# A change to a kernel

A Trainium2 kernel in Tile for eight cores. Each change is traced through the code before it is run; then its result is given, and at the end why.

## The inputs

From the reference program:

~~~python
D_MODEL = 1024
BATCH = 1
SEQ = 256
DEPTH = 1
DEC_BATCH = 1
DEC_SEQ = 2048
PAST_LEN = 128
EPS = 1e-6
POOL_WINDOWS = (2, 4, 8, 16)
POOL_GROUPS = len(POOL_WINDOWS)
POOL_WIDTH = D_MODEL
POOL_GDIM = POOL_WIDTH // POOL_GROUPS
FOUR_GROUPS = 4
FOUR_WIDTH = D_MODEL // 2
FOUR_GDIM = FOUR_WIDTH // FOUR_GROUPS
ATTN_HEADS = 4
ATTN_WIDTH = D_MODEL // 2
HEAD_DIM = ATTN_WIDTH // ATTN_HEADS
N_MEM = 256
N_BRANCH = 3
IN_SPLITS = (POOL_WIDTH, POOL_WIDTH, FOUR_WIDTH, FOUR_WIDTH, ATTN_WIDTH, ATTN_WIDTH, N_BRANCH * D_MODEL)
IN_WIDTH = sum(IN_SPLITS)
kernel_name = "gated_pool_fourier_memxattn_encoder"
_drawn_inputs = setup_float32
def setup_float32(seed: int = 0) -> dict:
    key = jax.random.key(0)
    ks = jax.random.split(key, 20)
    f32 = jnp.float32
    nrm = lambda k, shp, s: jax.random.normal(k, shp, f32) * s
    return {
        'x_prompt': nrm(ks[0], (BATCH, SEQ, D_MODEL), 1.0),
        'x_sample': nrm(ks[1], (DEC_BATCH, DEC_SEQ, D_MODEL), 1.0),
        'mem_prompt': nrm(ks[2], (BATCH, N_MEM, D_MODEL), 1.0),
        'mem_sample': nrm(ks[3], (DEC_BATCH, N_MEM, D_MODEL), 1.0),
        'norm_in': 1.0 + nrm(ks[4], (DEPTH, D_MODEL), 0.05),
        'norm_mem': 1.0 + nrm(ks[5], (DEPTH, D_MODEL), 0.05),
        'w_in': nrm(ks[6], (DEPTH, D_MODEL, IN_WIDTH), D_MODEL ** -0.5),
        'w_pool_grp': nrm(ks[7], (DEPTH, POOL_GROUPS, POOL_GDIM, POOL_GDIM), POOL_GDIM ** -0.5),
        'pool_scale': 1.0 + nrm(ks[8], (DEPTH, POOL_WIDTH), 0.05),
        'w_four_grp': nrm(ks[9], (DEPTH, FOUR_GROUPS, FOUR_GDIM, FOUR_GDIM), FOUR_GDIM ** -0.5),
        'w_kv': nrm(ks[10], (DEPTH, D_MODEL, 2 * ATTN_WIDTH), D_MODEL ** -0.5),
        'w_pool_out': nrm(ks[11], (DEPTH, POOL_WIDTH, D_MODEL), POOL_WIDTH ** -0.5),
        'w_four_out': nrm(ks[12], (DEPTH, FOUR_WIDTH, D_MODEL), FOUR_WIDTH ** -0.5),
        'w_attn_out': nrm(ks[13], (DEPTH, ATTN_WIDTH, D_MODEL), ATTN_WIDTH ** -0.5),
        'b_gate': nrm(ks[14], (DEPTH, N_BRANCH * D_MODEL), 0.1),
        'w_o': nrm(ks[15], (DEPTH, D_MODEL, D_MODEL), D_MODEL ** -0.5),
        'norm_f': 1.0 + nrm(ks[16], (D_MODEL,), 0.05),
    }
def setup_float32(seed=0):
    import zlib
    import numpy as np
    out = dict(_drawn_inputs(seed))
    spreads = {}
    factors = {'norm_mem': 8.0, 'pool_scale': 4.466, 'b_gate': 4.364}
    for name, (base, spread) in spreads.items():
        noise = np.random.default_rng([zlib.crc32(name.encode()), seed]).standard_normal(out[name].shape)
        drawn = base * np.exp(spread * noise) if base else spread * noise
        out[name] = __import__('jax').numpy.asarray(drawn.astype(out[name].dtype))
    for name, factor in factors.items():
        out[name] = (out[name] * factor).astype(out[name].dtype)
    return out
def setup_inputs():
    return {k: jnp.asarray(v).astype(jnp.bfloat16) for k, v in setup_float32(0).items()}
~~~

## The kernel

This version passes the check below.

~~~python
from contextlib import ExitStack
import numpy as np
import ml_dtypes
import concourse.bass as bass
from concourse import mybir
from concourse.expressions import smax, smin
from concourse.libnrt import PhysicalAddress, logical_to_physical_core_id
from concourse.replica_groups import get_dma_mask_from_physical
BF = mybir.dt.bfloat16
F32 = mybir.dt.float32
ALU = mybir.AluOpType
ACT = mybir.ActivationFunctionType
AX = mybir.AxisListType
GROUPS = [list(range(8))]
NP_BF = ml_dtypes.bfloat16
EPS = 1e-6
WIN = (2, 4, 8, 16)
CA, CP, CB = 0, 128, 160
NT = 288
def input_shard_spec():
    s = ("core_a", "core_b", "hbm")
    return {"mem_prompt": (None, s, None), "mem_sample": (None, s, None)}
def _bases(r):
    return 64 * r, 1024 + 64 * r, 960 - 64 * r, 1984 - 64 * r
HALO = {(0, 0): 0, (1, 0): 9, (2, 1): 18, (3, 1): 26, (0, 1): 34, (1, 1): 42, (2, 0): 50, (3, 0): 58}
def _selection_tables():
    out = np.zeros((8, 116, 116), np.float32)
    for r in range(8):
        for s, b in enumerate(_bases(r)):
            for h, (first, load) in enumerate(((b - 8, max(b - 8, 0)), (b + 64, min(b + 64, 2040)))):
                for c in range(8):
                    if 0 <= first + c < 2048:
                        out[r, HALO[s, h] + first + c - load, 16 * s + 8 * h + c] = 1
        base = min(max(32 * r - 8, 0), 208)
        for c in range(48):
            t = 32 * r - 8 + c
            if 0 <= t < 256:
                out[r, 66 + t - base, 64 + c] = 1
        n0, n1 = (8 if r else 0), 17
        if r:
            terms = ((n0, (1, 1, 1, 1)), (HALO[3, 1], (1, 1, -1, -1)), (HALO[2, 1], (1, -1, -1, 1)), (n1, (1, -1, 1, -1)))
        else:
            terms = ((n0, (1, 1, 0, 0)), (n1, (1, -1, 0, 0)), (114, (0, 0, 1, 1)), (115, (0, 0, 1, -1)))
        for row, signs in terms:
            out[r, row, 112:116] = signs
    return out.astype(NP_BF)
def _pair_table():
    p = np.arange(128)
    return np.concatenate([(p[:, None] % n == p[None, :] % n).astype(np.float32) for n in (64, 32)], axis=1)
def _dft_tables():
    S = 2048
    sc = 0.5 / np.sqrt(S * 128.0)
    n = (64 * np.arange(8)[:, None, None] + 16 * np.arange(4)[None, None, :] + np.arange(16)[None, :, None]).reshape(128, 4)
    out = np.zeros((8, 128, 4, 260), np.float32)
    alt = np.zeros((8, 128, 66), np.float32)
    for r in range(8):
        f = np.array([64 * r, 960 - 64 * r])
        ev = (f[:, None] + 2 * np.arange(33)).reshape(-1)
        od = (f[:, None] + 2 * np.arange(32) + 1).reshape(-1)
        o = 0
        for fn in (np.cos, np.sin):
            for k in (ev, od):
                out[r, :, :, o:o + len(k)] = fn(2 * np.pi * ((n[..., None] * k) % S) / S) * sc
                o += len(k)
        out[r, 0, 0, 196:260] = np.where(od % 4 == 1, sc, -sc)
        alt[r, 0] = np.where(ev % 4 == 0, sc, -sc)
    SP = 256
    scp = 0.5 / np.sqrt(SP * 128.0)
    tp = np.zeros((8, 128, 2, 64), np.float32)
    R, q = np.meshgrid(np.arange(8), np.arange(16), indexing="ij")
    for r in range(8):
        s = 32 * r + np.arange(32)
        for i in range(2):
            tok = (32 * R + 16 * i + q).reshape(-1)
            ang = 2 * np.pi * ((tok[:, None] * s[None, :]) % SP) / SP
            tp[r, :, i, :32] = np.cos(ang) * scp
            tp[r, :, i, 32:] = np.sin(ang) * scp
    return out.astype(NP_BF), alt.astype(NP_BF), tp.astype(NP_BF)
def _channel_table():
    k = np.arange(128)
    ang = 2 * np.pi * ((k[:, None] * k[None, :]) % 128) / 128
    return np.concatenate([np.cos(ang), np.sin(ang)], axis=1).astype(NP_BF)
def _edge_table():
    out = np.zeros((8, 4, 32), np.float32)
    for r in range(8):
        t = np.concatenate([64 * r + np.arange(8), 2040 - 64 * r + np.arange(8), 32 * r + np.arange(8), 32 * r + 24 + np.arange(8)])
        S = np.repeat([2048, 256], 16)
        for g, w in enumerate(WIN):
            out[r, g] = w / (np.minimum(t + w // 2, S) - np.maximum(t - w // 2, 0))
    return out
def kernel(tc, ins, outs):
    nc = tc.nc
    PEe, DV, AC, PO, SY = nc.tensor, nc.vector, nc.scalar, nc.gpsimd, nc.sync
    ORDERED = {mybir.EngineType.PE, mybir.EngineType.Activation, mybir.EngineType.DVE}
    selt = nc.inline_tensor(_selection_tables(), name="c_sel")
    dft, alt, dftp = _dft_tables()
    dftt = nc.inline_tensor(dft, name="c_dft")
    altt = nc.inline_tensor(alt, name="c_alt")
    dftpt = nc.inline_tensor(dftp, name="c_dftp")
    chant = nc.inline_tensor(_channel_table(), name="c_chan")
    edget = nc.inline_tensor(_edge_table(), name="c_edge")
    identt = nc.inline_tensor(np.eye(128, dtype=np.float32).astype(NP_BF), name="c_ident")
    pairt = nc.inline_tensor(_pair_table(), name="c_pair")
    xs_in, xp_in = ins["x_sample"], ins["x_prompt"]
    w_in = ins["w_in"]
    with ExitStack() as es:
        cst = es.enter_context(tc.sbuf_pool(name="cst", bufs=1))
        wr = es.enter_context(tc.sbuf_pool(name="wr", bufs=8))
        act = es.enter_context(tc.sbuf_pool(name="act", bufs=1))
        tmp = es.enter_context(tc.sbuf_pool(name="tmp", bufs=3))
        early_stack = ExitStack()
        ear = early_stack.enter_context(tc.sbuf_pool(name="early", bufs=1))
        psp = es.enter_context(tc.psum_pool(name="ps", bufs=8))
        def ps(dt=F32):
            return psp.tile([128, 512 if dt == F32 else 1024], dt, tag="ps", name="ps")
        def wslot():
            return wr.tile([128, 8, 512], BF, tag="w", name="w")
        def wtile(src, nk=8, after=None):
            t = wslot()
            v = t[:] if nk == 8 else t[:].rearrange("p k n -> p (k n)").rearrange("p (k n) -> p k n", k=nk)
            return behind(SY.dma_start(out=v, in_=src.rearrange("(k p) n -> p k n", p=128)), after, v)
        def behind(d, after, v=None):
            if after is not None:
                tc.add_manual_dep(d.ins, after.ins.name, mybir.DependencyInfo(mybir.DependencyClass.Sync, mybir.DependencyReason.DATA),
                                  reason="load behind the exchange")
            return v
        def win(c, after=None):
            return wtile(w_in[0, :, c * 512:(c + 1) * 512], after=after)
        xA = ear.tile([128, 1024], BF, name="xA")
        xB = ear.tile([128, 1024], BF, name="xB")
        xH = ear.tile([116, 1024], BF, name="xH")
        xP = ear.tile([128, 256], BF, name="xP")
        mem = ear.tile([128, 1024], BF, name="mem")
        sel = ear.tile([116, 116], BF, name="sel")
        ident = cst.tile([128, 128], BF, name="ident")
        vrow = ear.tile([128, 128], BF, name="vrow")
        epst = cst.tile([128, 1], F32, name="epst")
        warm = ear.tile([128, 128], BF, name="warm")
        sq0 = cst.tile([128, 1], F32, name="sq0")
        DV.memset(epst[:], EPS)
        DV.memset(warm[:], 0.0)
        DV.memset(vrow[:], 0.0)
        DV.memset(mem[64:128, :], 0.0)
        eps4 = cst.tile([128, 1], F32, name="eps4")
        DV.memset(eps4[:], 4 * EPS)
        mhalf = cst.tile([128, 1], F32, name="mhalf")
        DV.memset(mhalf[:], -0.5)
        w_pg0 = wslot()
        v_pg0 = w_in[0, :, 1024:1536].rearrange("(k p) n -> p k n", p=128)
        pid = SY.partition_id()
        AC.dma_start(out=w_pg0[:, 0:2, :], in_=v_pg0[:, 0:2, :])
        AC.dma_start(out=vrow[0:8, :], in_=ins["norm_in"][0, :].rearrange("(k p) -> k p", p=128))
        AC.activation(sq0[:], epst[:], ACT.Sqrt)
        xv = xs_in[0].rearrange("(s n) c -> s n c", s=2)
        SY.dma_start(out=xA[:], in_=xv[:, bass.ds(pid * 64, 64), :])
        SY.dma_start(out=xB[:], in_=xv[:, bass.ds(960 - pid * 64, 64), :])
        SY.dma_start(out=xP[:], in_=xp_in[0, bass.ds(pid * 32, 32), :].rearrange("r (h c) -> h r c", h=4))
        PO.dma_start(out=ident[:], in_=identt[:, :])
        pr = ear.tile([128, 128], F32, name="pr")
        PO.dma_start(out=pr[:], in_=pairt[:, 128:256])
        for k in (2, 5):
            SY.dma_start(out=w_pg0[:, k:k + 3, :], in_=v_pg0[:, k:k + 3, :])
        w_pg1 = wslot()
        w_pg = [w_pg0, w_pg1]
        for k in (0, 4):
            SY.dma_start(out=w_pg1[:, k:k + 4, :], in_=w_in[0, :, 1536:2048].rearrange("(k p) n -> p k n", p=128)[:, k:k + 4, :])
        for a, n, b in ((0, 9, smax(pid * 64 - 8, 0)), (9, 9, 1016 + pid * 64), (18, 8, 1024 - pid * 64), (26, 8, smin(2048 - pid * 64, 2040))):
            SY.dma_start(out=xH[a:a + n, :], in_=xs_in[0, bass.ds(b, n), :])
        PO.dma_start(out=xH[114:116, :], in_=xv[:, 512:513, :])
        ppid = PO.partition_id()
        for a, b in ((34, ppid * 64 + 64), (50, 952 - ppid * 64)):
            PO.dma_start(out=xH[a:a + 16, :], in_=xv[:, bass.ds(b, 8), :])
        PO.dma_start(out=xH[66:114, :], in_=xp_in[0, bass.ds(smin(smax(ppid * 32 - 8, 0), 208), 48), :])
        for nm, a, b in (("norm_mem", 8, 16), ("pool_scale", 16, 24), ("b_gate", 24, 48)):
            PO.dma_start(out=vrow[a:b, :], in_=ins[nm][0, :].rearrange("(k p) -> k p", p=128))
        w_q = win(6)
        SY.dma_start(out=sel[:], in_=selt[bass.ds(pid, 1), :, :].rearrange("o p c -> (o p) c"))
        SY.dma_start(out=mem[0:32, :], in_=ins["mem_prompt"][0, :, :])
        SY.dma_start(out=mem[32:64, :], in_=ins["mem_sample"][0, :, :])
        edge = ear.tile([128, 4, 32], F32, name="edge")
        SY.dma_start(out=edge[:], in_=edget[bass.ds(pid, 1), :, :].rearrange("o g t -> (o g t)").partition_broadcast(128))
        w_ag = win(7)
        w_fv = win(4)
        w_k = wtile(ins["w_kv"][0, :, 0:512])
        w_v = wtile(ins["w_kv"][0, :, 512:1024])
        w_pv = [win(0), win(1)]
        w_fg = win(5)
        w_mg = [win(8)]
        wg = ear.tile([128, 4, 2, 256], BF, name="wg")
        SY.dma_start(out=wg[:], in_=ins["w_pool_grp"][0].rearrange("g (i p) d -> p g i d", p=128))
        wfg = ear.tile([128, 4, 128], BF, name="wfg")
        SY.dma_start(out=wfg[:], in_=ins["w_four_grp"][0].rearrange("g p d -> p g d"))
        chan = ear.tile([128, 256], BF, name="chan")
        DT = ear.tile([128, 4, 260], BF, name="DT")
        AT = ear.tile([128, 66], BF, name="AT")
        TP = ear.tile([128, 2, 64], BF, name="TP")
        startup = tc.manual_schedule(engines=ORDERED)
        startup.__enter__()
        tA = [ps(), ps()]
        tR = [ps(), ps(), None]
        first = [ps(), ps(), ps(), ps()]
        def warm_up(n):
            for i in range(n):
                PEe.matmul(first[3][:], lhsT=warm[:], rhs=warm[:].unsqueeze(1).to_broadcast([128, 4, 128]), start=True, stop=True)
        warm_up(9)
        def square_sums(src, T, nm, n=512, between=None):
            qa, r = (ear.tile([T, 1], F32, name=f"q{i}{nm}") for i in range(2))
            ja = tmp.tile([128, 1024], BF, tag="ja", name="ja", bufs=3)
            if n:
                AC.activation(ja[0:T, 0:n], src[:, 0:n], ACT.Square, scale=1.0 / 32, accum_out=qa[:])
            if n == 1024:
                return qa, None, r
            qb = ear.tile([T, 1], F32, name=f"q2{nm}")
            DV.scalar_tensor_tensor(ja[0:T, n:1024], src[:, n:1024], 1.0 / 1024, src[:, n:1024], op0=ALU.mult, op1=ALU.mult,
                                    accum_out=qb[:])
            if between:
                between()
            DV.tensor_scalar(qb[:], qb[:], EPS, None, op0=ALU.add)
            return qa, qb, r
        def root(q, T):
            AC.activation(q[2][:], q[0][:], ACT.Sqrt, bias=(epst[0:T, :] if q[1] is None else q[1][:]))
        def pool_root(q, T, nm):
            r = ear.tile([T, 1], F32, name="rp" + nm)
            PO.tensor_scalar(q[0][:], q[0][:], EPS, None, op0=ALU.add)
            PO.tensor_tensor(r[:], q[0][:], mhalf[0:T, :], op=ALU.pow)
            return r
        def scale_rows(src, q):
            DV.reciprocal(q[2][:], q[2][:])
            DV.tensor_scalar(src[:], src[:], q[2][:], None, op0=ALU.mult)
        vec = cst.tile([128, 8], F32, name="vec")
        xt = act.tile([128, 8, NT], BF, name="xt")
        xh = ear.tile([128, 8, 116], BF, name="xh")
        xs = ear.tile([128, 8, 368], BF, name="xs")
        def transposes(src, d, n):
            ts = []
            for h in range(2):
                t = ps()
                for kk in range(4):
                    k = 4 * h + kk
                    PEe.matmul(t[:, kk * n:(kk + 1) * n], lhsT=src[:, k * 128:(k + 1) * 128], rhs=d, start=True, stop=True)
                ts.append(t[:, 0:4 * n].rearrange("p (k c) -> p k c", k=4))
            return ts
        R0, RN = CP, NT - CP
        def diag(r, nm):
            d = ear.tile([128, 128], BF, name="d" + nm)
            DV.tensor_scalar(d[:], ident[:], r[:], None, op0=ALU.mult)
            return d
        def evac(k, t, c0, n, act):
            if act:
                AC.activation(xt[:, k, c0:c0 + n], t, ACT.Copy, scale=vec[:, k:k + 1])
            else:
                DV.tensor_scalar(xt[:, k, c0:c0 + n], t, vec[:, k:k + 1], None, op0=ALU.mult)
        def first_tiles(ks, c0, n):
            for k in ks:
                for m, t in enumerate(first):
                    PEe.matmul(t[:, c0:c0 + n], lhsT=w_pg[0][:, k, m * 128:(m + 1) * 128], rhs=xt[:, k, c0:c0 + n], start=k == 0, stop=k == 7)
        def rest(k):
            bank, o = (k % 2, k // 2) if k < 6 else (2, k - 6)
            return tR[bank][:, o * RN:(o + 1) * RN]
        def transpose_rest(ks):
            for k in ks:
                if k == 6:
                    tR[2] = ps()
                t = rest(k)
                PEe.matmul(t[:, 32:RN], lhsT=xB[:, k * 128:(k + 1) * 128], rhs=dB[:], start=True, stop=True)
                PEe.matmul(t[:, 0:32], lhsT=xP[:, (k % 2) * 128:(k % 2 + 1) * 128], rhs=dP[:, (k // 2) * 32:(k // 2 + 1) * 32], start=True, stop=True)
        PEe.matmul(tR[0][:, 488:496], lhsT=vrow[0:8, :], rhs=ident[0:8, 0:8], start=True, stop=True)
        qA = square_sums(xA, 128, "A", n=608, between=lambda: DV.tensor_copy(vec[:], tR[0][:, 488:496]))
        root(qA, 128)
        DV.reciprocal(qA[2][:], qA[2][:])
        dA = diag(qA[2], "A")
        warm_up(4)
        def early(k):
            return tR[1 - k][:, 0:128] if k < 2 else tA[k % 2][:, (k // 2) * 128:(k // 2 + 1) * 128]
        def evac_a(k, act):
            evac(k, early(k), 0, 128, act)
        for k in (0, 1, 2, 4, 6, 3, 5, 7):
            PEe.matmul(early(k), lhsT=xA[:, k * 128:(k + 1) * 128], rhs=dA[:], start=True, stop=True)
        qB = square_sums(xB, 128, "B", n=704, between=lambda: evac_a(0, False))
        evac_a(1, True)
        qP = ear.tile([128, 1], F32, name="qP")
        jP = tmp.tile([128, 1024], BF, tag="ja", name="ja", bufs=3)
        AC.activation(jP[:, 0:256], xP[:], ACT.Square, scale=1.0 / 32, accum_out=qP[:])
        first_tiles((0, 1), 0, 128)
        sP = tR[0]
        PEe.matmul(sP[:, 480:481], lhsT=pr[:], rhs=qP[:], start=True, stop=True)
        rP = ear.tile([128, 1], F32, name="rP")
        for k in (2, 3, 4, 6):
            evac_a(k, k % 2 == 1)
        root(qB, 128)
        AC.activation(rP[:], sP[:, 480:481], ACT.Sqrt, bias=epst[:])
        DV.reciprocal(qB[2][:], qB[2][:])
        DV.reciprocal(rP[:], rP[:])
        dB = diag(qB[2], "B")
        dP = diag(rP, "P")
        evac_a(5, True)
        evac_a(7, True)
        first_tiles((2, 3, 4, 6, 5), 0, 128)
        transpose_rest(range(6))
        transpose_rest(range(6, 8))
        first_tiles((7,), 0, 128)
        for k in range(8):
            evac(k, rest(k), R0, RN, k in (1, 3, 5))
        first_tiles(range(8), R0, RN)
        AC.activation(sq0[:], epst[:], ACT.Tanh)
        def norm_late(src, T, nm):
            r = pool_root(square_sums(src, T, nm, n=1024), T, nm)
            DV.tensor_scalar(src, src, r[:], None, op0=ALU.mult)
        def halos():
            for h, t in enumerate(transposes(xH, sel[:], 116)):
                DV.tensor_tensor(xh[:, 4 * h:4 * h + 4, :], t, vec[:, 4 * h:4 * h + 4].unsqueeze(2).to_broadcast([128, 4, 116]), op=ALU.mult)
        fp = ear.tile([128, 2, 8, 128], BF, name="fp")
        ft = ear.tile([128, 8, 368], BF, tag="sums", name="sums", bufs=2)
        ft = ft[:].rearrange("p k c -> p (k c)")[:, 0:2016].rearrange("p (i k c) -> p i k c", i=4, k=8)
        def halves(t):
            return t.rearrange("p k (s c) -> p k s c", s=2)
        def fold_pairs(i, op):
            a, b = halves(xt[:, :, CA:CA + 128]), halves(xt[:, :, CB:CB + 128])
            for s in range(2):
                DV.tensor_tensor(ft[:, 2 * i + s, :, :], a[:, :, s, 1:64], b[:, :, 1 - s, 63:0:-1], op=op)
        def fold(i, op):
            fv = ft.rearrange("p (q s) k c -> p s k q c", q=2)
            DV.tensor_tensor(halves(fp[:, i, :, :])[:, :, :, 1:64], fv[:, 0], fv[:, 1], op=op)
            DV.tensor_copy(halves(fp[:, i, :, :])[:, :, :, 0],
                           xh[:, :, 112:116].rearrange("p k (q a) -> p k q a", a=2)[:, :, :, i])
        xsv = xs[:, :, 0:320].rearrange("p k (s c) -> p k s c", s=4)
        def segments(i):
            c0 = (CA, CB)[i]
            DV.tensor_copy(xsv[:, :, 2 * i:2 * i + 2, 8:72], xt[:, :, c0:c0 + 128].rearrange("p k (s c) -> p k s c", s=2))
        def seg_halos():
            hv = xh[:, :, 0:64].rearrange("p k (s h c) -> p k s h c", s=4, h=2)
            for h, c in ((0, 0), (1, 72)):
                DV.tensor_copy(xsv[:, :, :, c:c + 8], hv[:, :, :, h, :])
            DV.tensor_copy(xs[:, :, 320:368], xh[:, :, 64:112])
        fills = [None, None, lambda: (segments(0), segments(1)), lambda: norm_late(xH[:], 116, "H"), None, lambda: fold_pairs(0, ALU.add),
                 lambda: (norm_late(mem[0:64, :], 64, "M"), fold_pairs(1, ALU.subtract)), halos]
        def proj(w, m):
            t = ps()
            for k in range(8):
                PEe.matmul(t[:, 0:NT], lhsT=w[:, k, m * 128:(m + 1) * 128], rhs=xt[:, k, :], start=k == 0, stop=k == 7)
            return t
        def silu2(dst, t):
            th = tmp.tile([128, NT], F32, tag="th", name="th")
            AC.activation(th[:], t[:, 0:NT], ACT.Tanh, scale=0.5)
            DV.scalar_tensor_tensor(dst, th[:], 1.0, t[:, 0:NT], op0=ALU.add, op1=ALU.mult)
        Us = ear.tile([128, 2, 512], BF, name="Us")
        Up = ear.tile([32, 512], BF, name="Up")
        pp = act.tile([128, 8, NT], BF, name="pp")
        vecm = cst.tile([128, 48], F32, name="vecm")
        mnT = ear.tile([128, 8, 64], BF, name="mnT")
        Ks = ear.tile([128, 256], BF, name="Ks")
        Vs = ear.tile([64, 512], BF, name="Vs")
        def fourier_u():
            for i in range(2):
                t = ps()
                for k in range(8):
                    PEe.matmul(t[:], lhsT=fp[:, i, k, :], rhs=w_fv[:, k, :], start=k == 0, stop=k == 7)
                last = AC.copy(Us[:, i, :], t[:])
            return last
        def fourier_up():
            t = ps()
            for k in range(8):
                for h in range(4):
                    PEe.matmul(t[h * 32:(h + 1) * 32, 0:128], lhsT=xt[:, k, CP:CP + 32], rhs=w_fv[:, k, h * 128:(h + 1) * 128],
                               start=k == 0, stop=k == 7, tile_position=(0, h * 32))
            for h in range(4):
                last = AC.copy(Up[:, h * 128:(h + 1) * 128], t[h * 32:(h + 1) * 32, 0:128])
            return last
        sums, dw = {-1: xs}, {}
        G = act.tile([128, 8, 3, NT], BF, name="G")
        gv = G[:].rearrange("p j b t -> p (j b t)")
        def window(g):
            a, st = sums[g - 1], max(1, 2 ** g)
            L = 368 - 2 ** (g + 1) + 1
            b = ear.tile([128, 8, 368], BF, tag="sums", name="sums", bufs=2)
            DV.tensor_tensor(b[:, :, 0:L], a[:, :, 0:L], a[:, :, st:st + L], op=ALU.add)
            sums[g] = b
        def scaled(g):
            dw[g] = (gv[:, g * 8 * NT:(g + 1) * 8 * NT].rearrange("p (k t) -> p k t", k=8) if g < 3
                     else ear.tile([128, 8, NT], BF, name="dw3")[:])
            AC.mul(dw[g], xt[:], float(WIN[g]))
        def deviation(g):
            hw, a = WIN[g] // 2, sums[g]
            for e, s0 in enumerate((8, 304, 328, 352)):
                DV.tensor_tensor(a[:, :, s0 - hw:s0 - hw + 8], a[:, :, s0 - hw:s0 - hw + 8],
                                 edge[:, g, 8 * e:8 * e + 8].unsqueeze(1).to_broadcast([128, 8, 8]), op=ALU.mult)
            for c0, s0 in ((CA, 8), (CB, 168)):
                d = dw[g][:, :, c0:c0 + 128].rearrange("p k (s c) -> p k s c", s=2)
                DV.tensor_tensor(d, a[:, :, s0 - hw:s0 - hw + 160].rearrange("p k (s c) -> p k s c", s=2)[:, :, :, 0:64], d, op=ALU.subtract)
            d = dw[g][:, :, CP:CP + 32]
            DV.tensor_tensor(d, a[:, :, 328 - hw:360 - hw], d, op=ALU.subtract)
        def pool(g):
            for i in range(2):
                c = 2 * g + i
                t = ps()
                for k in range(8):
                    PEe.matmul(t[:, 0:NT], lhsT=w_pv[c // 4][:, k, (c % 4) * 128:(c % 4 + 1) * 128], rhs=dw[g][:, k, :], start=k == 0, stop=k == 7)
                AC.mul(pp[:, c, :], t[:, 0:NT], 1.0 / WIN[g])
        def mem_rows():
            vps2 = ps()
            PEe.matmul(vps2[:, 0:48], lhsT=vrow[:], rhs=ident[:, 0:48], start=True, stop=True)
            DV.tensor_copy(vecm[:, 8:16], vps2[:, 8:16])
            DV.tensor_scalar(vecm[:, 16:48], vps2[:, 16:48], 0.5, None, op0=ALU.mult)
            t = ps()
            for k in range(8):
                PEe.matmul(t[:, k * 64:(k + 1) * 64], lhsT=mem[:, k * 128:(k + 1) * 128], rhs=ident[:, 0:64], start=True, stop=True)
            DV.tensor_tensor(mnT[:], t[:].rearrange("p (k m) -> p k m", k=8),
                             vecm[:, 8:16].unsqueeze(2).to_broadcast([128, 8, 64]), op=ALU.mult)
        def kv():
            t = ps()
            for h in range(4):
                for k in range(8):
                    PEe.matmul(t[:, h * 64:(h + 1) * 64], lhsT=w_k[:, k, h * 128:(h + 1) * 128], rhs=mnT[:, k, :], start=k == 0, stop=k == 7)
            AC.copy(Ks[:], t[:, 0:256])
            t = ps()
            for k in range(8):
                for h in range(2):
                    PEe.matmul(t[h * 64:(h + 1) * 64, 0:256], lhsT=mnT[:, k, :], rhs=w_v[:, k, h * 256:(h + 1) * 256],
                               start=k == 0, stop=k == 7, tile_position=(0, h * 64))
            for h in range(2):
                last = AC.mul(Vs[:, h * 256:(h + 1) * 256], t[h * 64:(h + 1) * 64, 0:256], 0.5)
            return last
        spg = act.tile([128, 8, NT], BF, name="spg")
        def second_tiles(c):
            ts = [ps(), ps()]
            for k in range(8):
                for m, t in enumerate(ts):
                    PEe.matmul(t[:, 0:NT], lhsT=w_pg[1][:, k, (c - 4 + m) * 128:(c - 3 + m) * 128], rhs=xt[:, k, :], start=k == 0, stop=k == 7)
            return ts
        for c in range(8):
            if c in (4, 6):
                first += second_tiles(c)
            silu2(spg[:, c, :], first[c])
            if fills[c]:
                fills[c]()
        qT = act.tile([128, 4, NT], BF, name="qT")
        qside = [lambda: (seg_halos(), fold(0, ALU.add), fold(1, ALU.subtract), scaled(0)), lambda: (mem_rows(), window(0)), lambda: window(1),
                 lambda: (deviation(0), scaled(1))]
        for h in range(4):
            AC.mul(qT[:, h, :], proj(w_q, h)[:, 0:NT], float(128 ** -0.5))
            qside[h]()
        sag = act.tile([128, 4, NT], BF, name="sag")
        side = [lambda: None, lambda: (window(2), scaled(2)), lambda: deviation(1), lambda: (window(3), scaled(3))]
        for h in range(4):
            silu2(sag[:, h, :], proj(w_ag, h))
            side[h]()
        startup.__exit__(None, None, None)
        Uall = ear.tile([128, 8, 1024], BF, name="Uall")
        Upall = ear.tile([128, 2, 512], BF, name="Upall")
        Kall = ear.tile([128, 8, 256], BF, name="Kall")
        Vall = ear.tile([128, 4, 512], BF, name="Vall")
        with tc.collective(replica_groups=GROUPS, shared_outs=[Uall[:], Upall[:], Kall[:], Vall[:]], sems=4) as cc:
            late = tc.manual_schedule(engines=ORDERED)
            late.__enter__()
            deviation(2)
            deviation(3)
            fourier_u()
            kv()
            us = fourier_up()
            late.__exit__(None, None, None)
            i2 = cc.remote_dma_broadcast_einops(Kall[:], Ks[:], remote_sem=cc.sems[2], repeat="R p c -> S p R c")
            i3 = cc.remote_dma_broadcast_einops(Vall[:], Vs[:], remote_sem=cc.sems[3], repeat="R (i p) c -> S (R p) i c", sizes={"i": 4})
            i1 = cc.remote_dma_broadcast_einops(Upall[:], Up[:], remote_sem=cc.sems[1], repeat="R (i p) c -> S (R p) i c", sizes={"i": 2})
            i0 = cc.remote_dma_broadcast_einops(Uall[:], Us[:].rearrange("p i c -> p (i c)"), remote_sem=cc.sems[0], repeat="R (j p) c -> S (R p) j c", sizes={"j": 8})
            w_mg.append(win(9, after=us))
            behind(SY.dma_start(out=DT[:], in_=dftt[bass.ds(pid, 1)].rearrange("o p i s -> (o p) i s")), us)
            behind(SY.dma_start(out=AT[:], in_=altt[bass.ds(pid, 1)].rearrange("o p s -> (o p) s")), us)
            behind(SY.dma_start(out=TP[:], in_=dftpt[bass.ds(pid, 1)].rearrange("o p i s -> (o p) i s")), us)
            behind(SY.dma_start(out=chan[:], in_=chant[:, :]), us)
            w_mg += [win(10 + i, after=us) for i in range(4)]
            for g in range(4):
                pool(g)
            cc.wait_inc(cc.sems[2], i2, acquire=[Kall[:]])
            cc.wait_inc(cc.sems[3], i3, acquire=[Vall[:]])
            cc.wait_inc(cc.sems[0], i0, acquire=[Uall[:]])
            cc.wait_inc(cc.sems[1], i1, acquire=[Upall[:]])
        sfg = act.tile([128, 4, NT], BF, name="sfg")
        za, zb, zc = spg, sfg, sag
        CW = act.tile([128, 3, 4, 128], BF, name="CW")
        def job_za(c):
            g, d2 = c // 2, c % 2
            t = ps()
            for i in range(2):
                PEe.matmul(t[:, 0:NT], lhsT=wg[:, g, i, d2 * 128:(d2 + 1) * 128], rhs=pp[:, 2 * g + i, :], start=i == 0, stop=i == 1)
            DV.scalar_tensor_tensor(za[:, c, :], t[:, 0:NT], vecm[:, 16 + c:17 + c], spg[:, c, :], op0=ALU.mult, op1=ALU.mult)
        Kv = Kall[:].rearrange("p r (h m) -> p r h m", h=4)
        blocks = ((CA, 128, 2), (CB, 128, 2), (CP, 32, 0))
        PN, PT = {}, {}
        def softmax(t, nh):
            nm = tmp.tile([128, 2], F32, tag="nm", name="nm")
            DV.tensor_reduce(nm[:, 0:nh], t[:, 0:nh * 256].rearrange("p (h m) -> p h m", h=nh), axis=AX.X, op=ALU.max, negate=True)
            pe = tmp.tile([128, 2, 256], BF, tag="pe", name="pe")
            rs = tmp.tile([128, 2], F32, tag="rs", name="rs")
            for hh in range(nh):
                AC.activation(pe[:, hh, :], t[:, hh * 256:(hh + 1) * 256], ACT.Exp, bias=nm[:, hh:hh + 1], accum_out=rs[:, hh:hh + 1])
            DV.reciprocal(rs[:, 0:nh], rs[:, 0:nh])
            for hh in range(nh):
                DV.tensor_scalar(pe[:, hh, :], pe[:, hh, :], rs[:, hh:hh + 1], None, op0=ALU.mult)
            return pe
        def job_s(n):
            bi, hp = n // 2, n % 2
            c0, T, i0 = blocks[bi]
            t = ps()
            nh = 2 if T == 128 else 4
            for hh in range(nh):
                h = hp * 2 + hh
                keys = Kv[:, :, h, i0 * 16:i0 * 16 + 32].rearrange("p r (i m) -> p i r m", i=2)
                if T == 128:
                    PEe.matmul(t[:, hh * 256:(hh + 1) * 256], lhsT=qT[:, h, c0:c0 + T], rhs=keys, start=True, stop=True)
                else:
                    PEe.matmul(t[h * 32:(h + 1) * 32, 0:256], lhsT=qT[:, h, c0:c0 + T], rhs=keys, start=True, stop=True, tile_position=(0, h * 32))
            PN[n] = softmax(t, 2 if T == 128 else 1)
        def job_t(n):
            nh = 2 if n < 4 else 1
            tt = ps(BF)
            for a in range(2 * nh):
                PEe.transpose(tt[:, a * 128:(a + 1) * 128], PN[n][:, a // 2, (a % 2) * 128:(a % 2 + 1) * 128], ident[:])
            pt = act.tile([128, 2 * nh, 128], BF, name=f"pt{n}")
            AC.copy(pt[:], tt[:, 0:256 * nh].rearrange("p (a t) -> p a t", a=2 * nh))
            PT[n] = pt
        def job_pv(h):
            t = ps()
            for bi, (c0, T, i0) in enumerate(blocks):
                for i in range(2):
                    PEe.matmul(t[:, c0:c0 + T], lhsT=Vall[:, i0 + i, h * 128:(h + 1) * 128], rhs=PT[2 * bi + h // 2][:, (h % 2) * 2 + i, :] if T == 128 else PT[4][:, i, h * 32:(h + 1) * 32],
                               start=i == 0, stop=i == 1)
            DV.tensor_tensor(zc[:, h, :], t[:, 0:NT], sag[:, h, :], op=ALU.mult)
        def job_cw():
            for i in range(2):
                t = ps()
                for g in range(4):
                    PEe.matmul(t[:, g * 128:(g + 1) * 128], lhsT=chan[:, i * 128:(i + 1) * 128], rhs=wfg[:, g, :], start=True, stop=True)
                tv = t[:].rearrange("p (g d) -> p g d", g=4)
                AC.copy(CW[:, i, :, :], tv)
                if i == 1:
                    AC.mul(CW[:, 2, :, :], tv, -1.0)
        Uv = Uall[:].rearrange("p (q i) (a c) -> p q i a c", q=2, a=2)
        PQ = {}
        PARTS = ((0, 0, 0, 66), (0, 1, 66, 64), (1, 0, 130, 66), (1, 1, 196, 64))
        def job_d(g):
            gs = slice(g * 128, (g + 1) * 128)
            t = ps()
            for q, a, o, n in PARTS:
                for i in range(4):
                    PEe.matmul(t[:, o:o + n], lhsT=Uv[:, q, i, a, gs], rhs=DT[:, i, o:o + n], start=i == 0, stop=i == 3 and o > 0)
                if o == 0:
                    PEe.matmul(t[:, 0:66], lhsT=Uv[:, 1, 0, 0, gs], rhs=AT[:], start=False, stop=True)
            for i in range(2):
                PEe.matmul(t[:, 260:324], lhsT=Upall[:, i, gs], rhs=TP[:, i, :], start=i == 0, stop=i == 1)
            pq = tmp.tile([128, 324], BF, tag="pq", name="pq", bufs=2)
            pv = pq[:, 0:260].rearrange("p (q f k) -> p q f k", q=2, f=2)
            tv = t[:, 0:260].rearrange("p (q c) -> p q c", q=2)
            AC.copy(pv[:, :, :, 0:65:2], tv[:, :, 0:66].rearrange("p q (f m) -> p q f m", f=2))
            AC.copy(pv[:, :, :, 1:64:2], tv[:, :, 66:130].rearrange("p q (f m) -> p q f m", f=2))
            AC.copy(pq[:, 260:324], t[:, 260:324])
            PQ[g] = pq
        def job_ch(g):
            pq, y = PQ[g], ps()
            PEe.matmul(y[:, 0:130], lhsT=CW[:, 0, g, :], rhs=pq[:, 0:130], start=True, stop=True)
            PEe.matmul(y[:, 130:260], lhsT=CW[:, 1, g, :], rhs=pq[:, 130:260], start=True, stop=True)
            PEe.matmul(y[:, 260:292], lhsT=CW[:, 0, g, :], rhs=pq[:, 260:292], start=True, stop=False)
            PEe.matmul(y[:, 260:292], lhsT=CW[:, 2, g, :], rhs=pq[:, 292:324], start=False, stop=True)
            q = tmp.tile([128, 130], F32, tag="dq", name="dq", bufs=2)
            v = tmp.tile([128, 2, 128], F32, tag="dv", name="dv", bufs=2)
            AC.copy(q[:], y[:, 130:260])
            yv, qv = (x.rearrange("p (f k) -> p f k", f=2) for x in (y[:, 0:130], q[:]))
            vv = v[:].rearrange("p f (h c) -> p f h c", h=2)
            DV.tensor_tensor(vv[:, :, 0, :], yv[:, :, 0:64], qv[:, :, 0:64], op=ALU.subtract)
            for f in range(2):
                DV.tensor_tensor(vv[:, f, 1, :], yv[:, 1 - f, 64:0:-1], qv[:, 1 - f, 64:0:-1], op=ALU.add)
            for i, c0 in ((0, CA), (1, CB)):
                DV.tensor_tensor(zb[:, g, c0:c0 + 128], v[:, i, :], sfg[:, g, c0:c0 + 128], op=ALU.mult)
            DV.tensor_tensor(zb[:, g, CP:CP + 32], y[:, 260:292], sfg[:, g, CP:CP + 32], op=ALU.mult)
        def main_g(i):
            br, j = i // 8, i % 8
            t = proj(w_mg[br * 2 + j // 4], j % 4)
            AC.activation(G[:, j, br, :], t[:, 0:NT], ACT.Tanh, scale=0.5, bias=vecm[:, 24 + i:25 + i])
        mains = [lambda h=h: silu2(sfg[:, h, :], proj(w_fg, h)) for h in range(4)]
        mains += [lambda i=i: main_g(i) for i in range(24)]
        Z, S_, T_, V_, D_, C_ = ([(f, i) for i in range(n)] for f, n in
                                 ((job_za, 8), (job_s, 5), (job_t, 5), (job_pv, 4), (job_d, 4), (job_ch, 4)))
        CWJ = [(lambda _: job_cw(), 0)]
        jobs = [[Z[0]], [Z[1]], [Z[2], Z[3]], [S_[0]], [Z[4], S_[1]], [S_[2]], [Z[5], T_[0]], [Z[6], S_[3]], [T_[1]], [S_[4]], [T_[2]], [T_[3]], CWJ,
                [T_[4]], [V_[0]], [D_[0]], [D_[1]], [C_[0], V_[1]], [D_[2]], [C_[1], V_[2]], [D_[3]], [C_[2], V_[3]], [], [C_[3]],
                [], [Z[7]], [], []]
        assert len(jobs) == len(mains)
        for n, m in enumerate(mains):
            m()
            for f, i in jobs[n] if n < len(jobs) else ():
                f(i)
        tc.keep_in_program_order(AC.activation(sq0[:], epst[:], ACT.Sqrt))
        early_stack.close()
        lat = es.enter_context(tc.sbuf_pool(name="late", bufs=1, reuse_waits="tile"))
        w_po = [wtile(ins["w_pool_out"][0, :, h * 512:(h + 1) * 512]) for h in range(2)]
        w_fo = wtile(ins["w_four_out"][0], nk=4)
        w_ao = wtile(ins["w_attn_out"][0], nk=4)
        w_o = [wtile(ins["w_o"][0, :, h * 512:(h + 1) * 512]) for h in range(2)]
        units = {"A0": (CA, 64, 2, 0), "A1": (CA + 64, 64, 2, 1024), "P": (CP, 32, 4, 0), "B0": (CB, 64, 2, 960),
                 "B1": (CB + 64, 32, 4, 1984), "B2": (CB + 96, 32, 4, 2016)}
        DOWN = ("B0", "B1", "B2")
        rows = {nm: pid * 32 if nm == "P" else u[3] + pid * (-64 if nm in DOWN else 64) for nm, u in units.items()}
        xr, land = {}, {}
        nf = lat.tile([128, 512], BF, name="nf")
        nfp = lat.tile([128, 256], BF, name="nfp")
        id2 = lat.tile([128, 128], BF, name="id2")
        DV.tensor_scalar(id2[:], ident[:], 2.0, None, op0=ALU.mult)
        pair = lat.tile([128, 256], F32, name="pair")
        SY.dma_start(out=pair[:], in_=pairt[:, :])
        for h in range(2):
            SY.dma_start(out=nf[h * 64:(h + 1) * 64, :], in_=ins["norm_f"][h * 512:(h + 1) * 512].partition_broadcast(64))
        for h in range(4):
            SY.dma_start(out=nfp[h * 32:(h + 1) * 32, :], in_=ins["norm_f"][h * 256:(h + 1) * 256].partition_broadcast(32))
        for nm, (c0, T, nh, u0) in units.items():
            W = 1024 // nh
            src = (xp_in if nm == "P" else xs_in)[0, bass.ds(rows[nm], T), :]
            xr[nm] = lat.tile([128, W], BF, name="xr" + nm)
            for h in range(nh):
                SY.dma_start(out=xr[nm][h * T:(h + 1) * T, :], in_=src[:, h * W:(h + 1) * W])
        mT = lat.tile([128, 8, NT], BF, name="mT")
        for i, nms in enumerate((("A0", "A1"), ("B0", "P", "B1"), ("B2",))):
            lt, p0 = lat.tile([128, 8, 1024], BF, name=f"land{i}"), 0
            for nm in nms:
                land[nm] = lt[p0:p0 + units[nm][1], :, :]
                p0 += units[nm][1]
        out_p, out_s = outs[0], outs[1]
        is0 = pid == 0
        def outproj(c0, T, js, parts=1):
            jn = 2 if T == 64 else 1
            for j in js:
                t = ps()
                for jj in range(jn):
                    jc = j + jj
                    o = jj * 3 * T
                    ja = slice((jc % 4) * 128, (jc % 4 + 1) * 128)
                    jf = slice(jc * 128, (jc + 1) * 128)
                    for k in range(8):
                        PEe.matmul(t[:, o:o + T], lhsT=w_po[jc // 4][:, k, ja], rhs=za[:, k, c0:c0 + T], start=k == 0, stop=k == 7)
                    for k in range(4):
                        PEe.matmul(t[:, o + T:o + 2 * T], lhsT=w_fo[:, k, jf], rhs=zb[:, k, c0:c0 + T], start=k == 0, stop=k == 3)
                    for k in range(4):
                        PEe.matmul(t[:, o + 2 * T:o + 3 * T], lhsT=w_ao[:, k, jf], rhs=zc[:, k, c0:c0 + T], start=k == 0, stop=k == 3)
                t3 = tmp.tile([128, 480], BF, tag="t3", name="t3")
                t3v = t3[:, 0:jn * 3 * T].rearrange("p (j b t) -> p j b t", j=jn, b=3)
                tv = t[:, 0:jn * 3 * T].rearrange("p (j b t) -> p j b t", j=jn, b=3)
                s = tmp.tile([128, 160], BF, tag="s3", name="s3")
                sv = s[:, 0:jn * T].rearrange("p (j t) -> p j t", j=jn)
                n = T // parts
                cols = [slice(i * n, (i + 1) * n) for i in range(parts)]
                for c in cols:
                    DV.scalar_tensor_tensor(t3v[:, :, :, c], G[:, j:j + jn, :, c0 + c.start:c0 + c.stop], 1.0, tv[:, :, :, c], op0=ALU.add, op1=ALU.mult)
                for c in cols:
                    DV.tensor_tensor(sv[:, :, c], t3v[:, :, 0, c], t3v[:, :, 1, c], op=ALU.add)
                for c in cols:
                    DV.tensor_tensor(mT[:, j:j + jn, c0 + c.start:c0 + c.stop], sv[:, :, c], t3v[:, :, 2, c], op=ALU.add)
        LATE = ("B0", "B1", "B2")
        OWN = ("B1", "B2")
        Y = {}
        def final_steps(nm, ks):
            c0, T, nh, _ = units[nm]
            W = 1024 // nh
            if nm not in Y:
                Y[nm] = [ps()]
                if nm in LATE:
                    PEe.matmul(Y[nm][0][:, 0:W], lhsT=id2[:], rhs=xr[nm][:], start=True, stop=False)
            for k in ks:
                for h in range(nh):
                    a = h * W
                    PEe.matmul(Y[nm][0][h * T:(h + 1) * T, 0:W], lhsT=mT[:, k, c0:c0 + T], rhs=w_o[a // 512][:, k, a % 512:a % 512 + W],
                               start=k == 0 and nm not in LATE, stop=k == 7, tile_position=(0, h * T))
        def final_sums(nm, scaled=True):
            nh = units[nm][2]
            W = 1024 // nh
            jk = tmp.tile([128, 1024], BF, tag="ja", name="ja", bufs=3)
            qq = lat.tile([128, 1], F32, name="qq" + nm)
            y = lat.tile([128, 512], F32, tag="y", name="y", bufs=3)
            t = Y[nm][0]
            if nm not in LATE:
                DV.scalar_tensor_tensor(y[:, 0:W], xr[nm][:], 2.0, t[:, 0:W], op0=ALU.mult, op1=ALU.add)
            AC.activation(jk[:, 0:W], (t if nm in LATE else y)[:, 0:W], ACT.Square, scale=1.0 / 64, accum_out=qq[:])
            Y[nm] = [t, y, qq]
            if nm in LATE and scaled:
                final_scaled(nm)
        def final_scaled(nm):
            nh = units[nm][2]
            DV.tensor_tensor(Y[nm][1][:, 0:1024 // nh], Y[nm][0][:, 0:1024 // nh], (nf if nh == 2 else nfp)[:], op=ALU.mult)
        def final_mm(nm):
            final_steps(nm, range(8))
            final_sums(nm)
        def final_root(nm):
            nh = units[nm][2]
            t2 = ps()
            PEe.matmul(t2[:, 0:1], lhsT=pair[:, 0:128] if nh == 2 else pair[:, 128:256], rhs=Y[nm][2][:], start=True, stop=True)
            r = lat.tile([128, 1], F32, name="rf" + nm)
            AC.activation(r[:], t2[:, 0:1], ACT.Sqrt, bias=eps4[:], scale=4.0)
            DV.reciprocal(r[:], r[:])
            Y[nm].append(r)
        def final_norm(nm):
            nh = units[nm][2]
            if len(Y[nm]) < 4:
                final_root(nm)
            _, y, _, r = Y[nm]
            o = lat.tile([128, 1024 // nh], BF, name="o" + nm)
            if nm in LATE:
                DV.tensor_scalar(o[:], y[:, 0:1024 // nh], r[:], None, op0=ALU.mult)
            else:
                DV.scalar_tensor_tensor(o[:], y[:, 0:1024 // nh], r[:], (nf if nh == 2 else nfp)[:], op0=ALU.mult, op1=ALU.mult)
            return o
        def slot(nm, r):
            return 7 - r if nm in DOWN else r
        def deliver(cc, sent, landed):
            for arm in tc.SwitchCoreId([mybir.EngineType.Pool], n=128):
                rank = arm.logical % 8
                first = arm.logical - rank
                root = PhysicalAddress.from_phys(logical_to_physical_core_id(first, arm.node_id_4), node_id=arm.node_id_4)
                if rank:
                    mask = get_dma_mask_from_physical(arm.pa.phys, root.phys)
                    for sem, nm, o in sent:
                        c0, T, nh, u0 = units[nm]
                        W = 1024 // nh
                        pieces = [([o[h * T:(h + 1) * T, :]],
                                   [bass.Dst(land[nm][:, slot(nm, rank), h * W:(h + 1) * W], rid=root.rid, pnc=root.pnc, write_sem=sem.sem)])
                                  for h in range(nh)]
                        cc.remote_dma_fused([bass.RemoteDMATransfer(dma_engine_mask=mask, pieces=pieces)])
                else:
                    if sent:
                        cc.wait_entry_barrier(synchronizes=[land[nm] for _, nm, _ in sent])
                    n = sum(bin(get_dma_mask_from_physical(logical_to_physical_core_id(first + q, arm.node_id_4), root.phys)).count("1")
                            for q in range(1, 8))
                    for sem, nm, o in landed:
                        cc.wait_inc(sem, n, acquire=[land[nm]])
            for sem, nm, o in landed:
                c0, T, nh, u0 = units[nm]
                if nm == "P":
                    d = out_p[0].rearrange("(r p) c -> p r c", p=32)
                else:
                    d = out_s[0, 512 * (u0 // 512):512 * (u0 // 512) + 512, :].rearrange("(r p) c -> p r c", p=64)[u0 % 64:u0 % 64 + T]
                W = 1024 // nh
                if nm in OWN:
                    SY.dma_start(out=d, in_=land[nm], cond=is0)
                else:
                    for h in range(nh):
                        SY.dma_start(out=d[:, slot(nm, 0), h * W:(h + 1) * W], in_=o[h * T:(h + 1) * T, :], cond=is0)
                    peers = slice(0, 7) if nm in DOWN else slice(1, 8)
                    SY.dma_start(out=d[:, peers, :], in_=land[nm][:, peers, :], cond=is0)
        with tc.collective(replica_groups=GROUPS, shared_outs=[land[nm] for nm in units], sems=6) as cc:
            sem = dict(zip(units, cc.sems))
            def out_(nm):
                return sem[nm], nm, final_norm(nm)
            def own(unit, copies):
                _, nm, o = unit
                for h, copy in enumerate(copies):
                    if copy:
                        copy(land[nm][:, slot(nm, 0), h * 256:(h + 1) * 256], o[h * 32:(h + 1) * 32, :])
            with tc.manual_schedule(engines=ORDERED):
                outproj(CA, 160, range(8))
                outproj(CB, 64, (0,))
                final_mm("A0")
                final_mm("A1")
                final_mm("P")
                sA0 = out_("A0")
                deliver(cc, [sA0], [sA0])
                outproj(CB, 64, (2,))
                sA1 = out_("A1")
                deliver(cc, [sA1], [sA1])
                sP = out_("P")
                deliver(cc, [sP], [sP])
                outproj(CB, 64, (4, 6))
                outproj(CB + 64, 64, (0,))
                final_mm("B0")
                outproj(CB + 64, 64, (2,))
                sB0 = out_("B0")
                deliver(cc, [sB0], [sB0])
                outproj(CB + 64, 64, (4,))
                outproj(CB + 64, 64, (6,), parts=2)
                final_steps("B1", ())
                final_steps("B2", ())
                final_steps("B1", range(6))
                final_steps("B2", range(2))
                final_steps("B1", range(6, 8))
                final_sums("B1")
                final_steps("B2", range(2, 6))
                final_root("B1")
                final_steps("B2", range(6, 8))
                final_sums("B2", scaled=False)
                sB1 = out_("B1")
                final_scaled("B2")
                own(sB1, (DV.tensor_copy,) * 3)
                final_root("B2")
                own(sB1, (None,) * 3 + (AC.copy,))
                deliver(cc, [sB1], [sB1])
                sB2 = out_("B2")
                own(sB2, (DV.tensor_copy, DV.tensor_copy, DV.tensor_copy, AC.copy))
                deliver(cc, [sB2], [sB2])
~~~

## The check

Each version is built for the chip and then run in the instruction-level simulator with its race detector on. The run must end, and the outputs must be finite and agree with the reference within bounds. A version can fail by a data race, a semaphore race, a deadlock, NaN or inf, wrong values, a read of memory that it has not written, or a refusal by the build. The simulator fills memory that was never written with NaN and refuses most reads of bytes that still belong to an earlier tile. Tile gives a tile its slot at its first write; tiles of one tag take their slots in the order in which the code first writes them, while other ready work may be reordered; a deadlock over slots is found when the kernel is built.

## Change 1, to the kernel above

~~~diff
--- before.py
+++ after.py
@@ -278,14 +278,15 @@
             PEe.matmul(early(k), lhsT=xA[:, k * 128:(k + 1) * 128], rhs=dA[:], start=True, stop=True)
         qB = square_sums(xB, 128, "B", n=704, between=lambda: evac_a(0, False))
         evac_a(1, True)
+        evac_a(2, False)
         qP = ear.tile([128, 1], F32, name="qP")
         jP = tmp.tile([128, 1024], BF, tag="ja", name="ja", bufs=3)
         AC.activation(jP[:, 0:256], xP[:], ACT.Square, scale=1.0 / 32, accum_out=qP[:])
-        first_tiles((0, 1), 0, 128)
+        first_tiles((0, 1, 2), 0, 128)
         sP = tR[0]
         PEe.matmul(sP[:, 480:481], lhsT=pr[:], rhs=qP[:], start=True, stop=True)
         rP = ear.tile([128, 1], F32, name="rP")
-        for k in (2, 3, 4, 6):
+        for k in (4, 3, 6):
             evac_a(k, k % 2 == 1)
         root(qB, 128)
         AC.activation(rP[:], sP[:, 480:481], ACT.Sqrt, bias=epst[:])
@@ -295,7 +296,7 @@
         dP = diag(rP, "P")
         evac_a(5, True)
         evac_a(7, True)
-        first_tiles((2, 3, 4, 6, 5), 0, 128)
+        first_tiles((4, 3, 6, 5), 0, 128)
         transpose_rest(range(6))
         transpose_rest(range(6, 8))
         first_tiles((7,), 0, 128)
~~~

### Trace

1. Hunks in order.
 - Hunk 1a adds `evac_a(2, False)` after `evac_a(1, True)`: a VectorE read of `tA[0][:, 128:256]` and `vec[:, 2:3]`, writing `xt[:, 2, 0:128]`.
 - Hunk 1b makes the first call `first_tiles((0, 1, 2), 0, 128)`: four matmuls for k=2, into `first[0..3]`, move ahead of the `sP` matmul.
 - Hunk 1c turns the loop `(2, 3, 4, 6)` into `(4, 3, 6)`.
 - Hunk 2 turns `(2, 3, 4, 6, 5)` into `(4, 3, 6, 5)`. No tile, tag, semaphore or shape is added.

2. Coverage of `xt[:, k, 0:128]`. The evacuations now run 0 (inside `between`), 1, 2, 4, 3, 6, 5, 7: eight slices, each once. The `act` argument is `k % 2 == 1`, so 4 and 6 stay on VectorE and 3 on ScalarE; 2 is passed False, the same engine as before. No slice is lost or doubled.

3. Coverage of the accumulation. For columns 0:128 the k order is 0, 1, 2, then 4, 3, 6, 5, then 7. All eight appear once. `start=k == 0` falls on the first and `stop=k == 7` on the last. Does moving k=2 disturb another group in the same bank? The only other group in `first[m]` is `first_tiles(range(8), R0, RN)`, columns 128:288, whose `start` clears the bank's bits after the first group has finished all its adds; the Trainium skill's PSUM page says that flag clears bits, not data. The warm-up matmuls into `first[3]` come earlier, and k=0 overwrites columns 0:128. The sum is the same up to rounding order.

4. Is k=2 written before it is read? `early(2)` is `tA[0][:, 128:256]`, written by the third matmul of the loop `(0, 1, 2, 4, 6, 3, 5, 7)`. `vec` is written by the `tensor_copy` in qA's `between`. The matmul reads `xt[:, 2, 0:128]` after `evac_a(2, False)` in code order, so the tracked dependency makes PE wait for VectorE. `w_pg[0][:, 2, :]` comes from `for k in (2, 5): SY.dma_start(out=w_pg0[:, k:k + 3, :]...)`, printed far above. Every operand has its writer.

5. Can the fixed per-engine order deadlock?
 - VectorE: qB's `scalar_tensor_tensor`, `evac_a(0)`, the EPS add, `evac_a(2)`, `evac_a(4)`, `evac_a(6)`, then the reciprocals.
 - ScalarE: Square of xB, `evac_a(1)`, Square into `jP`, `evac_a(3)`, the two roots, `evac_a(5)`, `evac_a(7)`.
 - PE: eight transposes, k=0, 1, 2 tiles, `sP`, later tiles.

 The k=2 matmul waits for VectorE's `evac_a(2)`, which needs only transposes that PE issued earlier and the earlier VectorE copy into `vec`. `sP` needs `qP` from ScalarE, which waits on the xP load and, through `evac_a(1)`, an earlier transpose. `root(qB)` needs the EPS add and the Square. The reciprocal of `rP` needs the root of `sP`, hence the k=2 matmuls, hence `evac_a(2)`, which stands earlier on VectorE than that reciprocal. All edges point backwards.

6. Bank contention. `evac_a(2)` reads `tA[0]`, which also holds k=4 and k=6. PE writes those before the read in code order, and same-bank pairs on two engines are serialized, so the read waits for k=6. `tA[0]` is read by VectorE only (2, 4, 6) and `tA[1]` by ScalarE only (3, 5, 7). `sP` writes `tR[0]` columns 480:481 after ScalarE's `evac_a(1)` read of that bank, as earlier. No unordered pair appears.

7. Slots of `ps`. First writes: `first[3]`, `tR[0]`, `tR[1]`, `tA[0]`, `tA[1]`, `first[0..2]`, then `tR[2]` as the ninth. Is a slot free by `tR[2]`? `tA[0]` ends with `evac_a(6)` and `tA[1]` with `evac_a(7)`, both ahead of `transpose_rest(range(6, 8))` and dependent on nothing after it. The `ja` tag keeps its three uses here in the same order.

8. Legality: the new VectorE instruction has the form of the other `evac` calls, one PSUM tensor input with an SBUF scalar and an SBUF output, all starting at partition 0. Nothing differs in dtype or shape.

9. Weighing: the riskiest new access is the earlier PE read of `xt[:, 2, 0:128]`; the added `evac_a(2, False)`, standing before `first_tiles((0, 1, 2), 0, 128)`, closes it. No fault was found, and the forecast is a pass.

Verdict before the run: it passes the check (chance of passing: 96 in 100).

### Result

The version passed the check.

## Why change 1 passed

A near version read memory that it had not written, or went out of bounds:

~~~text
concourse.bass_interp.WorkerFailure: Worker process crashed during simulation: 1 (exit code 1), 2 (exit code 1), 3 (exit code 1), 4 (exit code 1), 5 (exit code 1), 6 (exit code 1), 7 (exit code 1), 8 (exit code 1)
Worker 1 raised RuntimeError: Attempt to read data for sbuf tensor xt_212 (id: 39) accessed memory that's uninitialized
(The other workers' errors are in this exception's `raised`, and on stderr.)
~~~

From that version to this one:

~~~diff
--- before.py
+++ after.py
@@ -279,4 +279,5 @@
         qB = square_sums(xB, 128, "B", n=704, between=lambda: evac_a(0, False))
         evac_a(1, True)
+        evac_a(2, False)
         qP = ear.tile([128, 1], F32, name="qP")
         jP = tmp.tile([128, 1024], BF, tag="ja", name="ja", bufs=3)
@@ -286,5 +287,5 @@
         PEe.matmul(sP[:, 480:481], lhsT=pr[:], rhs=qP[:], start=True, stop=True)
         rP = ear.tile([128, 1], F32, name="rP")
-        for k in (2, 4, 3, 6):
+        for k in (4, 3, 6):
             evac_a(k, k % 2 == 1)
         root(qB, 128)
~~~

The weakest place is the moved read. `first_tiles((0, 1, 2), 0, 128)` now reads `xt[:, 2, 0:128]` ahead of the loop that used to fill it. The added `evac_a(2, False)` writes that slice earlier in the code, from `tA[0][:, 128:256]`, which the third matmul over `xA` has filled. Dependencies are tracked from the order of the code, so the k=2 matmuls wait for this VectorE write.

The near version's lines show what the call prevents. There `evac_a(2, False)` is absent and 2 is the first entry of `for k in (2, 4, 3, 6)`, which stands after `first_tiles`. The matmul's read then precedes every write of the slice, and the run ended with `sbuf tensor xt_212` `accessed memory that's uninitialized`. The message names the tensor, not the instruction; the k=2 matmul is likely the reader, since the two versions differ in nothing else. That the read is refused comes from the message, and the order from the code.

The added call also closes no cycle. It needs only earlier PE writes and the earlier VectorE copy into `vec`, and on VectorE it follows the EPS add of `square_sums` for `xB` and precedes the reciprocals of `qB[2]` and `rP`. Each `xt` slice is still evacuated once, and k=0 to 7 each enter the sum once. This run settles nothing about the chip.

The trace in hindsight. The forecast was right. Step 4 decided it: it asked whether slice 2 is written before it is read and closed that with `evac_a(2, False)` standing first in the code. Step 5 then excluded a cycle between PE and VectorE. Recounted: eight evacuations, eight k values, and `tR[2]` as the ninth first write of tag `ps`, all as the trace says. The pass agrees with the steps on slots and accumulation, and the near version's message confirms the risk that step 9 ranked highest. No step rested on left-out lines.

To carry over. When a matmul over a k-slice is moved earlier in Tile code, check that the call which writes that slice has moved ahead of it too, and that it was removed from its old place so the slice is still written once.
